# A change to a kernel

A Trainium2 kernel in raw Bass. Each change is traced through the code before it is run; then its result is given, and at the end why.

## The inputs

From the reference program:

~~~python
D_MODEL = 1024
BATCH = 1
SEQ = 512
DEPTH = 2
CHUNK = 64
N_MIXERS = 2
HEAD_SIZE = 64
N_HEADS = D_MODEL // HEAD_SIZE
D_FF = 4 * D_MODEL
CONV_WIDTH = 3
D_DECAY_LORA = 64
D_AAA_LORA = 64
D_MV_LORA = 32
D_GATE_LORA = 160
N_CONV_LAYERS = (DEPTH + 1) // 2
N_RWKV_LAYERS = DEPTH // 2
N_VRES = max(N_RWKV_LAYERS - 1, 0)
N_MOD = 6
NORM_EPS = 1e-6
GN_EPS = 64e-5
DEPTH_2 = 1
N_MEM = 256
RET_HEADS = 4
RET_DV = D_MODEL // 2 // RET_HEADS
RET_DK = RET_DV // 2
RET_QK_W = RET_HEADS * RET_DK
RET_V_W = RET_HEADS * RET_DV
DIFF_HEADS = 4
DIFF_DH = D_MODEL // 2 // DIFF_HEADS // 2
DIFF_DV = 2 * DIFF_DH
DIFF_QK_W = DIFF_HEADS * 2 * DIFF_DH
DIFF_V_W = DIFF_HEADS * DIFF_DV
MIX_W = RET_V_W + DIFF_V_W
IN_COLS = 2 * RET_QK_W + 2 * RET_V_W + 2 * DIFF_QK_W + DIFF_V_W
XATTN_HEADS = 4
XATTN_DH = D_MODEL // XATTN_HEADS
D_FF_2 = ((8 * D_MODEL // 3 + 127) // 128) * 128
RET_CHUNK = 128
Q_BLOCK = 128
ROPE_BASE = 10000.0
EPS = 1e-6
_drawn_inputs = setup_inputs
def setup_inputs(seed=0):
    out = dict(first_inputs(seed))
    for name, value in second_inputs(seed + 1).items():
        if name != "x":
            out[name + "_2"] = value
    return out
def setup_inputs(seed=0):
    import zlib
    import numpy as np
    out = dict(_drawn_inputs(seed))
    spreads = {}
    factors = {'rw_w1': 8.0,
     'rw_w2': 8.0,
     'rw_a0': 6.881,
     'rw_a1': 6.792,
     'rw_a2': 6.791,
     'rw_k_k': 2.892,
     'rw_ln_w': 6.559,
     'rw_ln_b': 8.0,
     'ffn1_norm_2': 6.202,
     'mix_norm_2': 3.218,
     'ret_out_norm_2': 8.0,
     'diff_lq1_2': 4.721,
     'diff_lk1_2': 8.0,
     'diff_out_norm_2': 25.355,
     'xattn_norm_2': 8.0,
     'mem_norm_2': 8.0,
     'ffn2_norm_2': 21.338,
     'final_norm_2': 8.016}
    for name, (base, spread) in spreads.items():
        noise = np.random.default_rng([zlib.crc32(name.encode()), seed]).standard_normal(out[name].shape)
        drawn = base * np.exp(spread * noise) if base else spread * noise
        out[name] = __import__('jax').numpy.asarray(drawn.astype(out[name].dtype))
    for name, factor in factors.items():
        out[name] = (out[name] * factor).astype(out[name].dtype)
    return out
~~~

## The kernel

This version passes the check below. Parts that the changes do not touch are left out, as marked.

~~~python
from contextlib import ExitStack
import math
from concourse import mybir
F32 = mybir.dt.float32
F32R = mybir.dt.float32r
U32 = mybir.dt.uint32
ALU = mybir.AluOpType
ACT = mybir.ActivationFunctionType
AX = mybir.AxisListType.X
MUL, ADD, SUB, MAXO = ALU.mult, ALU.add, ALU.subtract, ALU.max
VECS = ["g00", "g01", "g10", "g11", "final_g", "cw0", "cw1", "cw2",
        "mu0", "mu1", "mu2", "mu3", "mu4", "mu5", "w0", "a0", "k_k", "k_a", "r_k", "ln_w", "ln_b",
        "ffn1_norm", "mix_norm", "xattn_norm", "mem_norm", "ffn2_norm", "final_norm",
        "ret_norm", "diff_norm"]
VOFF = {n: 8 * i for i, n in enumerate(VECS)}
NRAW = 4
NSPLIT = 3
# ... lines 18 to 28 stand in the diff
KIND = {n: k for n, k, _, _ in PROJ}
BLOCKS = {n: nb for n, _, nb, _ in PROJ}
DEPTH_K = {n: kc for n, _, _, kc in PROJ}
# ... lines 32 to 40 left out
WANT = pieces()
FIRST = {}
LAST = {}
for _u, _p in enumerate(WANT):
    FIRST.setdefault(_p[0], _u)
    LAST[_p[0]] = _u
HALT = FIRST["gw2"]
WHOLE = [u for n in ("da1", "ga1", "da2", "gb1") for u in range(FIRST[n], LAST[n] + 1)]
SPLIT = [u for u in range(len(WANT)) if u not in WHOLE]
# ... lines 50 to 55 stand in the diff
        if kind == "m":
            mms = [(a, k0 + i, i) for i in range(n)]
            ended = [a] if k0 + n == DEPTH_K[name] else []
        else:
# ... lines 60 to 66 stand in the diff
        self.sems = sems
        self.value = {}
        self.counted = False
# ... lines 70 to 73 left out
    def up(self, sem, *events, by=1):
        self.count[sem] += by
        for e in events:
            self.value[e] = (self.sems[sem], self.count[sem])
        return self.sems[sem], by
    def at(self, *event):
        return self.value[event] if self.counted else (None, 0)
# ... lines 81 to 84 left out
    def wait_ge(self, sem, value):
        if self.eng is not None and self.passed.get(sem.name, 0) < value:
            self.passed[sem.name] = value
            self.eng.wait_ge(sem, value)
class Counted:
    def then_inc(self, sem, by):
        return self
# ... lines 92 to 96 left out
class Banks:
    def __init__(self):
        self.place = {}
# ... lines 100 to 102 left out
        self.before = {}
        self.held = set()
    def take(self, key, hold=False):
# ... lines 106 to 111 left out
        earlier, self.before[b], self.place[key] = self.before.get(b), key, b
        return b, earlier
    def take_two(self, key, hold=False):
# ... lines 115 to 118 left out
        earlier = [self.before[i] for i in (b, b + 1) if i in self.before]
        self.before[b] = self.before[b + 1] = key
        self.place[key] = b
# ... lines 122 to 127 stand in the diff
SC = -math.exp(-0.5)
LAMBDA_INIT = 0.8 - 0.6 * math.exp(-0.3 * 0)
MIXES = [(3, 0), (1, "d"), (4, "a"), (5, "g"), (2, 0), (0, 1)]
MIXED = [t + f for f in range(8) for t in (8, 16)] + list(range(24, 32))
# ... lines 132 to 134 left out
    at = [[] for _ in range(25)]
# ... lines 136 to 145 left out
    for hf, i in enumerate([10, 14]):
# ... lines 147 to 206 left out
    at = [[] for _ in range(30)]
# ... lines 208 to 232 left out
    at[13] = [("inverse", "ret")] + at[13] + [("spread", "ret", 0), ("spread", "ret", 1)]
    at[14] += [("spread", "ret", 2), ("spread", "ret", 3)]
    at[17] += [("root", "diff"), ("inverse", "diff")]
    at[18] = [("spread", "diff", hh) for hh in range(3)] + at[18] + [("out", 2)]
    at[19] += [("out", 3), ("out", 4), ("root", "last")]
    at[20] = [("inverse", "last")] + at[20] + [("out", 5), ("out", 6)]
# ... lines 239 to 250 left out
    at = [[] for _ in range(20)]
# ... lines 252 to 263 left out
RESIDUAL = {"cw_out": ("x0", "c", "m0"), "mw2_0a": ("c", "c2", None), "mw2_0b": ("c2", "r", "r"),
            "w_o": ("back", "m", "m1"), "mw2_1a": ("m", "m2", None), "mw2_1b": ("m2", "fg", "fg"),
            "f1d": ("f1", "at", "at"), "w_out": ("at", "xa", "xa"), "wo": ("xa", "f2", "f2"),
            "f2d": ("f2", "end", "end")}
# ... lines 268 to 270 left out
def build(nc, D, out):
    ctx = ExitStack()
    with ctx:
# ... lines 274 to 281 left out
        S = Signals({n: ctx.enter_context(nc.semaphore("s_" + n)) for n in names})
        B = Banks()
        ps = ctx.enter_context(nc.psum_tensor("ps", [128, 8, 512], F32))
        X = sb("X", [128, 8, 512])
        GH = sb("GH", [128, 2, 512])
        vec = sb("vec", [128, 8 * len(VECS)])
        ident = sb("ident", [128, 128])
        bones = sb("bones", [128, 128])
        cen = sb("cen", [128, 128])
        ones = sb("ones", [128, 128])
# ... lines 292 to 295 left out
        coef = sb("coef", [128, 8])
# ... lines 297 to 302 left out
        r4 = sb("r4", [128, 8])
# ... lines 304 to 307 left out
        RG = SQ + 8192
        WK = RG + 40960
# ... lines 310 to 312 left out
        sqt = [sqa[:, 0], sqa[:, 1]]
        acc, rstd = sqa[:, 2], sqa[:, 3]
        raw_ = at_("raw", RG, [128, NRAW, 1024])
        WHs = at_("WHs", RG + 16384, [128, NSPLIT, 1024], F32R)
        WLs = at_("WLs", RG + 16384 + 4096 * NSPLIT, [128, NSPLIT, 1024], F32R)
        HH = at_("HH", WK, [128, 8, 512], F32R)
        HL = at_("HL", WK + 16384, [128, 8, 512], F32R)
        HID = at_("HID", WK + 32768, [128, 2, 22, 512], F32R)
        tmp_ = at_("tmp", WK + 122880, [128, 4, 512])
        cbc = at_("cbc", WK + 131072, [128, 1024])[:, :]
        ada = at_("ada", WK + 98304, [128, NADA, 1024])
        ada1 = at_("ada1", WK + 32768, [128, 16, 1024])
        HM = at_("HM", WK + 32768, [128, 2, 16, 512], F32R)
        cvt = at_("cvt", WK + 49152, [128, 2 * 528 + 2 * 512])
        HP = at_("HP", WK, [128, 8 * 513])
        MX = [[at_("M%d%s" % (i, n), WK + 16416 + 32768 * i + 16384 * j, [128, 8, 512], F32R) for j, n in enumerate("HL")]
# ... lines 329 to 354 left out
        H8 = HP[:, 0:4096].rearrange("p (f t) -> p f t", t=512)
        L, R = LR[:, 0], LR[:, 1]
        K, V, A = KVA[:, 0], KVA[:, 1], KVA[:, 2]
        one = eps6[:, 0:1]
# ... lines 359 to 382 left out
        mA, mR, m1 = [over(msk[:, 64 * i:64 * i + 64], 4) for i in (0, 1, 3)]
# ... lines 384 to 396 left out
        half = lambda u: slice(64 * u, 64 * u + 64)
# ... lines 398 to 410 left out
        hm = lambda k: (HM[:, 0, k], HM[:, 1, k])
        hid = lambda k: (HID[:, 0, k], HID[:, 1, k])
        xm = lambda i: (lambda k: (MX[i][0][:, k], MX[i][1][:, k]))
        def vc(name, f, w=1):
            return vec[:, VOFF[name] + f:VOFF[name] + f + w]
        def md(layer, j, f):
            u = layer * 48 + j * 8 + f
            return mod[:, u:u + 1]
        def gate(name, m):
            g = GATE[name]
            return md(*g, m) if isinstance(g, tuple) else g
        def gains(name):
            return fg1 if GAINS[name] == "fg1" else vc(GAINS[name], 0, 8)
        def taken(*key):
            return ps[:, B.place[key]]
# ... lines 426 to 429 left out
        def pe_program(pe, on):
            def bank(*key, hold=False):
                b, earlier = B.take(key, hold)
                if earlier is not None:
                    on.wait_ge(*S.at("free", *earlier))
                return ps[:, b]
# ... lines 436 to 450 left out
            def spread(tag, col=0, part="rb"):
                o = bank(part, tag)
                on.wait_ge(*S.at("rec", tag))
                for c in range(col, col + 4):
                    w = r4[:, c:c + 1].to_broadcast([128, 128])
                    t = pe.matmul(o[:, 128 * (c - col):128 * (c - col) + 128], w, ident[:, :], start=True, stop=True)
                t.then_inc(*S.up("mm_norm", ("full", part, tag)))
            def norm(tag):
                total(tag)
                spread(tag)
                if tag in TWICE:
# ... lines 462 to 470 stand in the diff
                    for i, (m, k, c) in enumerate(mms):
                        if k == 0:
                            o[m] = bank(name, m, hold=True)[:, 0:n]
                        hi, lo = x(k)
                        w = slice(128 * c, 128 * c + 128)
                        on.wait_ge(*S.at(*high(ready(k))))
# ... lines 477 to 500 left out
                    for m in ended:
                        B.release((name, m))
                    if after:
                        after(u - FIRST[name])
            def turn(o, x, events, sem, cols=4):
# ... lines 506 to 526 stand in the diff
            norm("r")
            def raw(u):
                on.wait_ge(*S.at("raw", u))
                return raw_[:, u % NRAW]
# ... lines 531 to 574 left out
            def ready(c, f):
                on.wait_ge(*S.at("l", f))
                on.wait_ge(*S.at("a2", f))
                on.wait_ge(*S.at("K2", f))
                on.wait_ge(*S.at("R", f))
# ... lines 580 to 748 left out
            for x in SCAN:
# ... lines 750 to 765 left out
                if x[0] == "bonus" and x[2] == 1:
                    f = x[1]
                    on.wait_ge(*S.at("bn", f))
                    o = bank("bonus", f)
                    pe.matmul(o, bones[:, :], sqt[f % 2], start=True, stop=True).then_inc(*S.up("mm_scan", ("full", "bonus", f)))
                if x[0] == "group":
# ... lines 772 to 780 stand in the diff
            def norm_within(tag):
                def after(i):
# ... lines 783 to 944 left out
            def recall_in(first):
                def mid(i, place, places):
# ... lines 947 to 956 left out
        def act_program(act, on):
            weights = [0]
            warmed = [0]
            def ahead(u, limit):
                while weights[0] < min(u + AHEAD + 1, limit):
# ... lines 962 to 976 left out
                    act.activation(WHs[:, SLOT[v], 0:n], raw_[:, v % NRAW, 0:n], ACT.Copy).then_inc(*S.up("w_hi", ("hi", v)))
            def warm(func):
                i = warmed[0]
                warmed[0] += 1
                on.wait_ge(*S.at("eps"))
# ... lines 982 to 990 stand in the diff
                    for m in ended:
                        if evac:
                            evac(m)
            def root(tag):
                on.wait_ge(*S.at("full", "norm", tag))
                on.wait_ge(*S.at("eps"))
                act.activation(r4[:, 0:4], taken("norm", tag)[:, 0:4], ACT.Sqrt, scale=1.0 / 1024,
                               bias=one).then_inc(*S.up("a_norm", ("root", tag), ("free", "norm", tag)))
            def spread(tag, o=rstd):
                part = "rb2" if tag in TWICE else "rb"
                on.wait_ge(*S.at("full", part, tag))
                act.activation(o, taken(part, tag), ACT.Copy).then_inc(*S.up("a_norm", ("rstd", tag), ("free", part, tag)))
            def norm(tag):
                root(tag)
                spread(tag)
            def norm_within(tag):
                def after(i):
# ... lines 1008 to 1016 left out
            def residual(name):
                def evac(m):
                    _, to, tag = RESIDUAL[name]
                    if not tag:
                        return
                    if m == 0:
                        warm(ACT.Sqrt)
                    on.wait_ge(*S.at("X", to, m))
                    square(tag, m, X[:, m])
                    if name in GAINS:
                        act.activation(HH[:, m], X[:, m], ACT.Identity,
                                       scale=gains(name)[:, m:m + 1]).then_inc(*S.up("a_in", ("HH", tag, m)))
                    if name == "mw2_1b":
                        if m:
                            on.wait_ge(*S.at("acc2", m - 1))
                        act.activation(r1, X[:, m], ACT.Square, scale=vc("final_g", m)).then_inc(*S.up("a_norm", ("sq2", m)))
                return evac
            def shifted(tag, layer, j, f):
                on.wait_ge(*S.at("t", tag, f))
# ... lines 1036 to 1051 stand in the diff
            shifted("a", 0, 0, 0)
            spread("a")
            shifted("a", 0, 0, 1)
            ahead(-1, HALT)
            def conv(n):
                j, what = n // 3, n % 3
                if what == 0:
                    on.wait_ge(*S.at("full", "cw_in", n))
                    if j >= 2:
                        on.wait_ge(*S.at("u", j - 2))
                    act.activation(cg[j % 2], taken("cw_in", n), ACT.Copy).then_inc(*S.up("a_evac", ("cg", j), ("free", "cw_in", n)))
                if what == 2:
# ... lines 1064 to 1070 stand in the diff
                    if m >= 4:
                        on.wait_ge(*S.at("mlo", name, m - 4))
                    act.activation(tmp_[:, m % 4], taken(name, m), ACT.Relu).then_inc(*S.up("a_evac", ("relu", name, m), ("free", name, m)))
                    on.wait_ge(*S.at("relu", name, m))
# ... lines 1075 to 1091 stand in the diff
                mu, i, f = *MIXES[t // 8], t % 8
                on.wait_ge(*S.at("hs", f))
                on.wait_ge(*S.at("omu"))
                if t // 8 == 4:
                    on.wait_ge(*S.at("used", LAST["wv"]))
                dst = ML[i][:, f] if t // 8 in (0, 4) else MW[i][:, f]
                act.activation(dst, H[:, f, 1:513], ACT.Identity,
                               scale=omu[:, 8 * mu + f:8 * mu + f + 1]).then_inc(*S.up("a_mix", ("mixa", t)))
# ... lines 1100 to 1124 left out
            def copied(name, key, dst):
                def evac(m):
# ... lines 1127 to 1145 left out
            def gated(j):
                def evac(m):
# ... lines 1148 to 1225 left out
            def group_norm(c, part):
# ... lines 1227 to 1233 left out
                if part == "root":
                    on.wait_ge(*S.at("full", "gsum", c))
                    act.activation(ur[:, 16 * c:16 * c + 16], taken("gsum", c)[:, 0:16], ACT.Sqrt, scale=1.0 / 64,
                                   bias=eps6[:, 1:2]).then_inc(*S.up("a_scan", ("gr", c), ("free", "gsum", c)))
# ... lines 1238 to 1264 left out
            for m in range(8):
                if m in (2, 4):
# ... lines 1267 to 1273 stand in the diff
                    root("fg")
                    on.wait_ge(*S.at("ms2"))
                    act.activation(r4[:, 4:8], r4[:, 4:8], ACT.Sqrt, scale=1.0 / 1024, bias=one).then_inc(*S.up("a_norm", ("root2",)))
                    warm(ACT.Sigmoid)
# ... lines 1278 to 1281 left out
            def ffn(n, tag):
# ... lines 1283 to 1287 left out
                def evac(m):
# ... lines 1289 to 1302 left out
            def attend(what, *x):
# ... lines 1304 to 1338 left out
                if what == "share":
# ... lines 1340 to 1344 left out
                    act.activation(EB[n % 5][0][:, 0:w], EB[n % 5][0][:, 0:w], ACT.Copy,
                                   scale=stat[:, 4 * e0 + 3:4 * e0 + 4]).then_inc(*S.up("a_attn", ("d0", n)))
# ... lines 1347 to 1381 left out
                if what == "msum":
                    on.wait_ge(*S.at("full", "norm", "mem"))
                    act.activation(r4[:, 0:2], taken("norm", "mem")[:, 0:2], ACT.Sqrt, scale=1.0 / 1024,
                                   bias=one).then_inc(*S.up("a_norm", ("root", "mem"), ("free", "norm", "mem")))
# ... lines 1386 to 1450 left out
        def dve_program(dve, on):
            weights = [0]
            ada_next = [16]
            def ahead(u, limit):
                while weights[0] < min(u + AHEAD + 1, limit):
                    v = weights[0]
                    weights[0] += 1
                    if v in POOLED or v in WHOLE:
                        continue
                    s, n = SLOT[v], 128 * WANT[v][4]
# ... lines 1461 to 1469 stand in the diff
                    for m in ended:
                        if evac:
                            evac(m)
            def dot(u, tile):
                on.wait_ge(*S.at("ada", u))
                on.wait_ge(*S.at("cs", 1))
                dve.tensor_tensor_reduce(tile, tile, cbc, 1.0, 0.0, MUL, ADD, mod[:, u:u + 1]).then_inc(*S.up("v_mod", ("dot", u)))
                on.wait_ge(*S.at("dot", u))
            def ada_step(i=0):
# ... lines 1479 to 1486 left out
            def inverse(tag):
                on.wait_ge(*S.at("root", tag))
                dve.reciprocal(r4[:, 0:4], r4[:, 0:4]).then_inc(*S.up("v_norm", ("rec", tag)))
            def norm_within(tag):
                def after(i):
# ... lines 1492 to 1499 left out
                    dve.tensor_copy(acc[:, 0:n], sqt[0][:, 0:n]).then_inc(*S.up("v_norm", ("acc", tag, f)))
                else:
                    on.wait_ge(*S.at("acc", tag, f - 1))
                    dve.tensor_tensor(acc[:, 0:n], acc[:, 0:n], sqt[f % 2][:, 0:n], ADD).then_inc(*S.up("v_norm", ("acc", tag, f)))
            def residual(name):
                def evac(m):
                    of, to, tag = RESIDUAL[name]
# ... lines 1507 to 1524 left out
                            dve.tensor_copy(acc2, r1).then_inc(*S.up("v_norm", ("acc2", m)))
                        else:
                            on.wait_ge(*S.at("acc2", m - 1))
                            dve.tensor_tensor(acc2, acc2, r1, ADD).then_inc(*S.up("v_norm", ("acc2", m)))
# ... lines 1529 to 1533 left out
                dve.scalar_tensor_tensor(out=dst, in0=X[:, f], scalar=scalar, in1=taken("rb", tag) if at_once else rstd, op0=MUL,
                                         op1=MUL).then_inc(*S.up("v_norm", ("t", tag, f), *free))
            def shifted_by_norm(tag, f):
                if f >= 2:
                    on.wait_ge(*S.at("HL", tag, f - 2))
                scaled(tag, f, sqt[f % 2], coef[:, f:f + 1])
            def shifted(tag, layer, j, f):
                on.wait_ge(*S.at("HH", tag, f))
                dve.scalar_tensor_tensor(out=HL[:, f], in0=sqt[f % 2], scalar=md(layer, j, f), in1=HH[:, f].bitcast(F32), op0=ADD,
                                         op1=SUB).then_inc(*S.up("v_in", ("HL", tag, f)))
            def coefficients(tag, layer, j, gname):
                on.wait_ge(*S.at("mod", 6 * layer + j))
                on.wait_ge(*S.at("mod", 6 * layer + j + 1))
                dve.scalar_tensor_tensor(out=coef[:, 0:8], in0=mod[:, layer * 48 + (j + 1) * 8:layer * 48 + (j + 2) * 8], scalar=1.0,
                                         in1=vc(gname, 0, 8), op0=ADD, op1=MUL).then_inc(*S.up("v_mod", ("coef", tag)))
                on.wait_ge(*S.at("coef", tag))
# ... lines 1550 to 1552 left out
            def first_sum(f, g, done):
                on.wait_ge(*S.at("sq", "a", g))
                on.wait_ge(*done)
                dve.tensor_tensor(H8[:, f], H8[:, f], H8[:, g], ADD).then_inc(*S.up("v_norm", ("acc", "a", g)))
            def first_dot(u):
                on.wait_ge(*S.at("vec"))
                dot(u, ada1[:, u])
                if u < 8:
                    dve.tensor_tensor(mod[:, u:u + 1], mod[:, u:u + 1], adab[:, u:u + 1], ADD).then_inc(*S.up("v_mod", ("col", u)))
                else:
                    on.wait_ge(*S.at("gb"))
                    f = u - 8
                    dve.scalar_tensor_tensor(out=coef[:, f:f + 1], in0=mod[:, u:u + 1], scalar=vc("g00", f), in1=oka[:, f:f + 1], op0=MUL,
                                             op1=ADD).then_inc(*S.up("v_mod", ("coef", "a", f)))
# ... lines 1567 to 1572 stand in the diff
                shifted("a", 0, 0, f)
                if f < 7:
                    first_dot(1 + f)
# ... lines 1576 to 1587 stand in the diff
            first_dot(8)
# ... lines 1589 to 1597 stand in the diff
                if what == 0 and j == 0:
                    on.wait_ge(*S.at("full", "cw_in", 0))
                    for u in uu:
                        dve.memset(u[:, 0:2], 0.0).then_inc(*S.up("v_evac", ("upad",)))
                if what == 1:
# ... lines 1603 to 1616 left out
                    dve.scalar_tensor_tensor(out=cv[c], in0=uu[i][:, 2:514], scalar=vc("cw2", j), in1=cv[c], op0=MUL,
                                             op1=ADD).then_inc(*S.up("v_evac", ("z", j)))
                if what == 2:
                    on.wait_ge(*S.at("full", "cw_in", n))
                    on.wait_ge(*S.at("z", j))
                    dve.tensor_tensor(cv[c], cv[c], taken("cw_in", n), MUL).then_inc(*S.up("v_evac", ("zb", j), ("free", "cw_in", n)))
# ... lines 1623 to 1629 stand in the diff
                    on.wait_ge(*S.at("mhi", name, m))
                    dve.tensor_tensor(x, x, x, MUL).then_inc(*S.up("v_evac", ("t2", name, m)))
                    on.wait_ge(*S.at("t2", name, m))
                    dve.tensor_tensor(HM[:, 1, m], x, HM[:, 0, m].bitcast(F32), SUB).then_inc(*S.up("v_in", ("mlo", name, m)))
# ... lines 1634 to 1655 stand in the diff
            dve.memset(H[:, :, 0:1], 0.0).then_inc(*S.up("v_mix", ("pad",)))
            for i in range(6):
                dve.tensor_scalar(omu[:, 8 * i:8 * i + 8], vc("mu%d" % i, 0, 8), -1.0, 1.0, MUL, ADD).then_inc(*S.up("v_mix", ("omu",)))
            dve.tensor_scalar(oka[:, :], vc("k_a", 0, 8), -1.0, 1.0, MUL, ADD).then_inc(*S.up("v_mix", ("oka",)))
# ... lines 1660 to 1688 left out
            def copied(name, key, dst):
                def evac(m):
                    if m % 2 == 0:
                        on.wait_ge(*S.at("full", name, m))
                        dve.tensor_copy(dst[:, m], taken(name, m)).then_inc(*S.up("v_evac", (key, m), ("free", name, m)))
# ... lines 1694 to 1887 left out
            for n in range(9):
                if n in (3, 5):
                    ahead(FIRST["w_o"] - 2 + n // 2, len(WANT))
                if n < 8:
                    on.wait_ge(*S.at("G", n))
                    on.wait_ge(*S.at("o", 3, n // 4 * 4))
                    dve.tensor_tensor(YT[:, n], YT[:, n], K[:, n], MUL).then_inc(*S.up("v_evac", ("og", n)))
# ... lines 1895 to 1901 stand in the diff
            mlp(1)
            def norms_within(i):
                ra, rb = r4[:, 0:4], r4[:, 4:8]
                if i == 0:
                    inverse("fg")
                    on.wait_ge(*S.at("rec", "fg"))
                    dve.tensor_tensor(rb, ra, ra, MUL).then_inc(*S.up("v_norm", ("rr",)))
                    on.wait_ge(*S.at("rr"))
                    on.wait_ge(*S.at("full", "norm", "fg2"))
                    dve.tensor_tensor(rb, rb, taken("norm", "fg2")[:, 0:4], MUL).then_inc(*S.up("v_norm", ("ms2",), ("free", "norm", "fg2")))
# ... lines 1912 to 1914 left out
                    dve.tensor_tensor(rb, rb, ra, MUL).then_inc(*S.up("v_norm", ("rec", "fg2")))
# ... lines 1916 to 1920 left out
            def ffn(n, tag):
# ... lines 1922 to 1927 left out
                    dve.tensor_tensor(pr[i], pr[i], pr[i - 1], MUL).then_inc(*S.up("v_evac", ("h3", n, j)))
                    on.wait_ge(*S.at("hhi", n, j))
                    dve.tensor_tensor(HID[:, 1, j], pr[i], HID[:, 0, j].bitcast(F32), SUB).then_inc(*S.up("v_in", ("hlo", n, j)))
                def evac(m):
# ... lines 1932 to 1938 left out
                    dve.tensor_tensor(pr[2 * (j % 4) + e], taken(name, m), rstd, MUL).then_inc(*S.up("v_evac", ("pr", n, j, e), ("free", name, m)))
# ... lines 1940 to 2048 left out
                    dve.tensor_tensor(MNs[:, 1, f], MEM[:, f], MNs[:, 0, f].bitcast(F32), SUB).then_inc(*S.up("v_in", ("mnlo", f)))
# ... lines 2050 to 2068 left out
                    dve.tensor_tensor(HL[:, f], sqt[f % 2], HH[:, f].bitcast(F32), SUB).then_inc(*S.up("v_in", ("HL", "xa", f)))
# ... lines 2070 to 2152 left out
        def sp_program(sp, on):
            def weights(first, last):
                for v in range(first, last):
                    name, kind, a, k, n = WANT[v]
                    if KIND[name] in "efg":
                        name, a = (name + "_m", a - WIDE[KIND[name]]) if kind == "m" else (name + "_k", a)
                    src = D[name][a, k] if kind != "m" else D[name][a, :, 128 * k:128 * (k + n)]
                    if v >= NRAW and not HALT <= v < HALT + NRAW:
                        on.wait_ge(*S.at("used" if v - NRAW in WHOLE else "lo", v - NRAW))
                    sp.dma_start(raw_[:, v % NRAW, 0:128 * n], src).then_inc(*S.up("w_raw%d" % (v % NRAW), ("raw", v), by=16))
# ... lines 2163 to 2177 stand in the diff
            weights(HALT, HALT + NRAW)
            on.wait_ge(*S.at("Y", 3, 1))
            sp.dma_start(X[:, :, :], D["x_keep"]).then_inc(*S.up("x_in", ("X", "back", 7), by=16))
            a, m = FIRST["w_in"] + AHEAD + NRAW, FIRST["w_out"] + AHEAD + NRAW
# ... lines 2182 to 2207 left out
def kernel(**inp):
# ... lines 2209 to 2305 left out
    arrays, D = {}, {}
# ... lines 2307 to 2309 left out
        D[n] = nc.dram_tensor("in_" + n, v.shape, mb.dt.from_np(v.dtype), kind="ExternalInput").ap()
    D["x_keep"] = nc.dram_tensor("x_keep", (128, 8, 512), mb.dt.float32, kind="Internal").ap()
# ... lines 2312 to 2316 left out
~~~

## The check

Each version is built for the chip and then run in the instruction-level simulator with its race detector on. The run must end, and the outputs must be finite and agree with the reference within bounds. A version can fail by a data race, a semaphore race, a deadlock, NaN or inf, wrong values, a read of memory that it has not written, or a refusal by the build. The simulator fills memory that was never written with NaN and refuses most reads of bytes that still belong to an earlier tile.

## Change 1, to the kernel above

~~~diff
--- before.py
+++ after.py
@@ -18,11 +18,11 @@
 NADA = 6
 AHEAD = 2
 PROJ = [("cw_in", "e", 24, 8), ("cw_out", "m", 8, 8),
-        ("mw1_0a", "e", 16, 8), ("mw2_0a", "m", 8, 16), ("mw1_0b", "m", 16, 8), ("mw2_0b", "m", 8, 16),
+        ("mw1_0a", "f", 16, 8), ("mw2_0a", "m", 8, 16), ("mw1_0b", "m", 16, 8), ("mw2_0b", "m", 8, 16),
         ("wv", "g", 8, 8), ("da1", "m", 1, 8), ("ga1", "m", 1, 8), ("da2", "k", 8, 1), ("gb1", "m", 1, 8),
         ("wk", "g", 8, 8), ("wr", "g", 8, 8),
         ("gw2", "k", 8, 2), ("w_o", "g", 8, 8),
-        ("mw1_1a", "e", 16, 8), ("mw2_1a", "m", 8, 16), ("mw1_1b", "m", 16, 8), ("mw2_1b", "m", 8, 16),
+        ("mw1_1a", "f", 16, 8), ("mw2_1a", "m", 8, 16), ("mw1_1b", "m", 16, 8), ("mw2_1b", "m", 8, 16),
         ("f1gu", "f", 44, 8), ("f1d", "m", 8, 22),
         ("w_in", "f", 24, 8), ("w_out", "g", 8, 8), ("wkv", "m", 16, 8), ("wq", "m", 8, 8), ("wo", "g", 8, 8),
         ("f2gu", "f", 44, 8), ("f2d", "m", 8, 22)]
@@ -50,6 +50,7 @@
 SLOT = {u: (i - SPLIT.index(HALT)) % NSPLIT for i, u in enumerate(SPLIT)}
 EARLIER = {u: SPLIT[i - NSPLIT] for i, u in enumerate(SPLIT) if i >= NSPLIT and not HALT <= u < HALT + NSPLIT}
 POOLED = range(FIRST["w_in"] + 8, LAST["w_in"] + 1)
+TOKENS = [slice(0, 256), slice(256, 512)]
 def steps(name):
     for u in range(FIRST[name], LAST[name] + 1):
         _, kind, a, k0, n = WANT[u]
@@ -60,7 +61,7 @@
             mms = [(a * n + i, k0, i) for i in range(n)]
             ended = [m for m, _, _ in mms] if k0 == DEPTH_K[name] - 1 else []
         yield u, mms, ended
-TWICE = ("a", "m0", "r", "m1")
+TWICE = ("a", "r")
 HIGH = {"HL": "HH", "zlo": "zhi", "mlo": "mhi", "xlo": "xhi", "oglo": "oghi", "hlo": "hhi", "olo": "ohi", "mnlo": "mnhi", "oxlo": "oxhi"}
 class Signals:
     def __init__(self, sems):
@@ -122,6 +123,8 @@
         if hold:
             self.held |= {b, b + 1}
         return b, earlier
+    def forget(self, key):
+        self.before.pop(self.place[(key,)])
     def release(self, key, n=1):
         for i in range(n):
             self.held.discard(self.place[key] + i)
@@ -462,9 +465,75 @@
                     spread(tag, 0, "rb2")
             def high(key):
                 return (HIGH[key[0]], *key[1:])
-            def dense(name, x, ready, n=512, after=None, mid=None):
-                o = {}
-                for u, mms, ended in steps(name):
+            def total_half(tag, hf):
+                o = bank("norm", tag, hf)
+                cs = (2 * hf, 2 * hf + 1)
+                on.wait_ge(*S.at("acc", tag, 6, hf))
+                for c in cs:
+                    pe.matmul(o[:, c:c + 1], acc[:, 128 * c:128 * c + 128], ones[:, 0:1], start=c == cs[0], stop=False)
+                on.wait_ge(*S.at("sq", tag, 7, hf))
+                for c in cs:
+                    t = pe.matmul(o[:, c:c + 1], sqt[1][:, 128 * c:128 * c + 128], ones[:, 0:1], start=False, stop=c == cs[1])
+                t.then_inc(*S.up("mm_norm", ("full", "norm", tag, hf)))
+            def spread_half(tag, hf):
+                o = bank("rb", tag, hf)
+                on.wait_ge(*S.at("rec", tag, hf))
+                for i in range(2):
+                    w = r4[:, 2 * hf + i:2 * hf + i + 1].to_broadcast([128, 128])
+                    t = pe.matmul(o[:, 128 * i:128 * i + 128], w, ident[:, :], start=True, stop=True)
+                t.then_inc(*S.up("mm_norm", ("full", "rb", tag, hf)))
+            def halves(name, x, ready, tag, then):
+                last, first, o = list(steps(name))[-2:], list(steps(then))[:3], {}
+                def ending(u, mms, hf, mid=None):
+                    for i, (m, k, c) in enumerate(mms):
+                        if mid and i == mid[0]:
+                            mid[1](tag, 0)
+                        hi, lo = (v[:, TOKENS[hf]] for v in x(k))
+                        d, w, s = o[m, hf][:, 0:256], slice(128 * c, 128 * c + 128), SLOT[u]
+                        on.wait_ge(*S.at("hi", u))
+                        on.wait_ge(*S.at(*ready(k)))
+                        pe.matmul(d, WHs[:, s, w], hi, start=i == 0, stop=False)
+                        pe.matmul(d, WHs[:, s, w], lo, start=False, stop=False)
+                        on.wait_ge(*S.at("lo", u))
+                        t = pe.matmul(d, WLs[:, s, w], hi, start=False, stop=i == 7)
+                    t.then_inc(*S.up("mm_dense", ("full", name, m, hf), *([("used", u)] if hf else [])))
+                def beginning(u, mms, hf):
+                    s, ts = SLOT[u], TOKENS[hf]
+                    on.wait_ge(*S.at("hi", u))
+                    for m, k, c in mms:
+                        if k == 0 and hf == 0:
+                            o[m] = bank(then, m, hold=True)
+                        on.wait_ge(*S.at("HH", tag, k, hf))
+                        pe.matmul(o[m][:, ts], WHs[:, s, 128 * c:128 * c + 128], HH[:, k, ts], start=k == 0 and hf == 0, stop=False)
+                    on.wait_ge(*S.at("lo", u))
+                    for m, k, c in mms:
+                        pe.matmul(o[m][:, ts], WLs[:, s, 128 * c:128 * c + 128], HH[:, k, ts], start=False, stop=False)
+                    on.wait_ge(*S.at("HL", tag, k, hf))
+                    for m, k, c in mms:
+                        t = pe.matmul(o[m][:, ts], WHs[:, s, 128 * c:128 * c + 128], HL[:, k, ts], start=False, stop=False)
+                    if hf:
+                        t.then_inc(*S.up("mm_dense", ("used", u)))
+                for hf in range(2):
+                    for u, mms, _ in last:
+                        m = mms[0][0]
+                        o[m, hf] = bank(name, m, hf, hold=hf == 1)
+                        if hf == 0:
+                            ending(u, mms, 0)
+                ending(*last[0][:2], 1, (4, total_half))
+                ending(*last[1][:2], 1, (0, spread_half))
+                beginning(*first[0][:2], 0)
+                for _, mms, _ in last:
+                    B.release((name, mms[0][0], 1))
+                total_half(tag, 1)
+                beginning(*first[1][:2], 0)
+                spread_half(tag, 1)
+                beginning(*first[2][:2], 0)
+                for u, mms, _ in first:
+                    beginning(u, mms, 1)
+                return o
+            def dense(name, x, ready, n=512, after=None, mid=None, part=slice(None), o=None):
+                o = o or {}
+                for u, mms, ended in list(steps(name))[part]:
                     s = SLOT[u]
                     apart = WANT[u][1] == "k" and not ended
                     on.wait_ge(*S.at("hi", u))
@@ -506,21 +575,24 @@
                 for j in range(cols):
                     t = pe.transpose(o[:, 128 * j:128 * j + 128], x(j), ident[:, :])
                 t.then_inc(*S.up(sem, *events))
-            o = bank("norm", "a")
+            o, idle = bank("norm", "a"), bank("idle")
             on.wait_ge(*S.at("ones"))
-            for f, done in ((0, ("acc", "a", 3)), (4, ("acc", "a", 6)), (7, ("sq", "a", 7))):
+            for f, done, n in ((0, ("acc", "a", 3), 18), (4, ("acc", "a", 7), 8)):
+                for _ in range(n):
+                    pe.matmul(idle[:, 0:128], ones[:, :], ones[:, :], start=True, stop=True)
                 on.wait_ge(*S.at(*done))
                 for c in range(4):
-                    t = pe.matmul(o[:, c:c + 1], H8[:, f, 128 * c:128 * c + 128], ones[:, 0:1], start=f == 0 and c == 0, stop=f == 7 and c == 3)
+                    t = pe.matmul(o[:, c:c + 1], H8[:, f, 128 * c:128 * c + 128], ones[:, 0:1], start=f == 0 and c == 0, stop=f == 4 and c == 3)
             t.then_inc(*S.up("mm_norm", ("full", "norm", "a")))
             on.wait_ge(*S.at("tables"))
             spread("a")
             spread("a", 0, "rb2")
+            B.forget("idle")
             dense("cw_in", h, lambda k: ("HL", "a", k))
-            dense("cw_out", hm, lambda k: ("zlo", k))
+            dense("cw_out", hm, lambda k: ("zlo", k), part=slice(0, -2))
+            o = halves("cw_out", hm, lambda k: ("zlo", k), "m0", "mw1_0a")
             for layer in (0,):
-                norm("m0")
-                dense("mw1_0a", h, lambda k: ("HL", "m0", k))
+                dense("mw1_0a", h, lambda k: ("HL", "m0", k), part=slice(3, None), o=o)
                 dense("mw2_0a", hm, lambda k: ("mlo", "mw1_0a", k))
                 dense("mw1_0b", h, lambda k: ("HL", "m0", k))
                 dense("mw2_0b", hm, lambda k: ("mlo", "mw1_0b", k))
@@ -772,9 +844,9 @@
                     group(*x[1:])
                 if x[0] == "through":
                     through(*x[1:])
-            dense("w_o", xm(0), lambda k: ("oglo", k))
-            norm("m1")
-            dense("mw1_1a", h, lambda k: ("HL", "m1", k))
+            dense("w_o", xm(0), lambda k: ("oglo", k), part=slice(0, -2))
+            o = halves("w_o", xm(0), lambda k: ("oglo", k), "m1", "mw1_1a")
+            dense("mw1_1a", h, lambda k: ("HL", "m1", k), part=slice(3, None), o=o)
             dense("mw2_1a", hm, lambda k: ("mlo", "mw1_1a", k))
             dense("mw1_1b", h, lambda k: ("HL", "m1", k))
             dense("mw2_1b", hm, lambda k: ("mlo", "mw1_1b", k))
@@ -982,9 +1054,9 @@
                 if i:
                     on.wait_ge(*S.at("warm", i - 1))
                 act.activation(st[:, 7:8], eps6[:, 0:1], func).then_inc(*S.up("a_warm", ("warm", i)))
-            def dense(name, evac=None, after=None):
+            def dense(name, evac=None, after=None, part=slice(None)):
                 limit = HALT if FIRST[name] < HALT else len(WANT)
-                for u, _, ended in steps(name):
+                for u, _, ended in list(steps(name))[part]:
                     ahead(u, limit)
                     if after:
                         after(u - FIRST[name])
@@ -1036,16 +1108,55 @@
                 if tag == "a":
                     on.wait_ge(*S.at("col", f))
                 act.activation(HH[:, f], sqt[f % 2], ACT.Identity, bias=md(layer, j, f)).then_inc(*S.up("a_in", ("HH", tag, f)))
+            def halves(name, layer):
+                to, tag = RESIDUAL[name][1:]
+                p, limit = FIRST["mw1_%da" % layer], HALT if layer == 0 else len(WANT)
+                def squared(f, hf):
+                    on.wait_ge(*S.at("acc", tag, f - 2))
+                    on.wait_ge(*S.at("X", to, f, hf))
+                    act.activation(sqt[f % 2][:, TOKENS[hf]], X[:, f, TOKENS[hf]], ACT.Square).then_inc(*S.up("a_norm", ("sq", tag, f, hf)))
+                def rooted(hf):
+                    cs = slice(2 * hf, 2 * hf + 2)
+                    on.wait_ge(*S.at("full", "norm", tag, hf))
+                    act.activation(r4[:, cs], taken("norm", tag, hf)[:, cs], ACT.Sqrt, scale=1.0 / 1024,
+                                   bias=one).then_inc(*S.up("a_norm", ("root", tag, hf), ("free", "norm", tag, hf)))
+                def shifted_half(f, hf):
+                    on.wait_ge(*S.at("t", tag, f, hf))
+                    act.activation(HH[:, f, TOKENS[hf]], sqt[f % 2][:, TOKENS[hf]], ACT.Identity,
+                                   bias=md(layer, 3, f)).then_inc(*S.up("a_in", ("HH", tag, f, hf), ("HH", tag, f)))
+                def factors(hf):
+                    on.wait_ge(*S.at("t", tag, 0, hf))
+                    act.activation(rstd[:, TOKENS[hf]], taken("rb", tag, hf)[:, 0:256],
+                                   ACT.Copy).then_inc(*S.up("a_norm", ("rstd", tag, hf), ("rstd", tag), ("free", "rb", tag, hf)))
+                ahead(p - 2, limit)
+                squared(6, 0)
+                squared(7, 0)
+                rooted(0)
+                squared(6, 1)
+                shifted_half(0, 0)
+                factors(0)
+                ahead(p - 1, limit)
+                shifted_half(1, 0)
+                squared(7, 1)
+                ahead(p, limit)
+                shifted_half(2, 0)
+                rooted(1)
+                shifted_half(0, 1)
+                factors(1)
+                shifted_half(1, 1)
+                shifted_half(2, 1)
+                ahead(p + 1, limit)
+                for f in (3, 4):
+                    shifted(tag, layer, 3, f)
             def first_square(f):
                 on.wait_ge(*S.at("X", "x0", f // 2 * 2 + 1))
                 act.activation(H8[:, f], X[:, f], ACT.Square).then_inc(*S.up("a_norm", ("sq", "a", f)))
-            for f in range(4):
+            warm(ACT.Sigmoid)
+            for f in range(8):
                 first_square(f)
             on.wait_ge(*S.at("cb"))
             act.activation(sqt[0], cbc[:, 0:512], ACT.Sigmoid).then_inc(*S.up("a_norm", ("csig", 0)))
             act.activation(sqt[1], cbc[:, 512:1024], ACT.Sigmoid).then_inc(*S.up("a_norm", ("csig", 1)))
-            for f in range(4, 8):
-                first_square(f)
             warm(ACT.Sqrt)
             root("a")
             ahead(-2, HALT)
@@ -1064,7 +1175,7 @@
                     on.wait_ge(*S.at("zb", j))
                     act.activation(HM[:, 0, j], cv[j % 4], ACT.Copy).then_inc(*S.up("a_evac", ("zhi", j)))
             dense("cw_in", conv, lambda i: shifted("a", 0, 0, i + 2) if i < 6 else None)
-            dense("cw_out", residual("cw_out"))
+            dense("cw_out", residual("cw_out"), part=slice(0, -2))
             def hidden(name):
                 def evac(m):
                     on.wait_ge(*S.at("full", name, m))
@@ -1075,17 +1186,13 @@
                     act.activation(HM[:, 0, m], tmp_[:, m % 4], ACT.Square).then_inc(*S.up("a_evac", ("mhi", name, m)))
                 return evac
             def mlp(layer):
-                warm(ACT.Sqrt)
-                root("m%d" % layer)
-                shifted("m%d" % layer, layer, 3, 0)
-                spread("m%d" % layer)
-                for f in range(1, 3):
-                    shifted("m%d" % layer, layer, 3, f)
+                halves(("cw_out", "w_o")[layer], layer)
                 def within(i):
-                    if i < 5:
-                        shifted("m%d" % layer, layer, 3, i + 3)
+                    if i < 6:
+                        shifted("m%d" % layer, layer, 3, i + 2)
                 for half in "ab":
-                    dense("mw1_%d%s" % (layer, half), hidden("mw1_%d%s" % (layer, half)), within if half == "a" else None)
+                    dense("mw1_%d%s" % (layer, half), hidden("mw1_%d%s" % (layer, half)), within if half == "a" else None,
+                          slice(3, None) if half == "a" else slice(None))
                     dense("mw2_%d%s" % (layer, half), residual("mw2_%d%s" % (layer, half)))
             mlp(0)
             def mix_first(t):
@@ -1267,7 +1374,7 @@
                     ahead(FIRST["w_o"] - 2 + m // 2, len(WANT))
                 on.wait_ge(*S.at("og", m))
                 act.activation(MX[0][0][:, m], YT[:, m], ACT.Copy).then_inc(*S.up("a_in", ("oghi", m)))
-            dense("w_o", residual("w_o"))
+            dense("w_o", residual("w_o"), part=slice(0, -2))
             mlp(1)
             def norms_within(i):
                 if i == 0:
@@ -1461,9 +1568,9 @@
                     on.wait_ge(*S.at("hi", v))
                     dve.tensor_tensor(WLs[:, s, 0:n], raw_[:, v % NRAW, 0:n], WHs[:, s, 0:n].bitcast(F32),
                                       SUB).then_inc(*S.up("w_lo", ("lo", v)))
-            def dense(name, evac=None, after=None):
+            def dense(name, evac=None, after=None, part=slice(None)):
                 limit = HALT if FIRST[name] < HALT else len(WANT)
-                for u, _, ended in steps(name):
+                for u, _, ended in list(steps(name))[part]:
                     ahead(u, limit)
                     if after:
                         after(u - FIRST[name])
@@ -1567,6 +1674,8 @@
             def first(f):
                 on.wait_ge(*S.at("coef", "a", f))
                 shifted_by_norm("a", f)
+                if f < 2:
+                    ahead(f - 2, HALT)
                 if f < 7:
                     first_dot(9 + f)
                 on.wait_ge(*S.at("col", f))
@@ -1576,12 +1685,13 @@
             first_sum(0, 1, S.at("sq", "a", 0))
             first_sum(0, 2, S.at("acc", "a", 1))
             first_sum(0, 3, S.at("acc", "a", 2))
+            first_sum(4, 5, S.at("sq", "a", 4))
+            first_sum(4, 6, S.at("acc", "a", 5))
+            first_sum(4, 7, S.at("acc", "a", 6))
             for i in range(2):
                 on.wait_ge(*S.at("csig", i))
                 dve.tensor_tensor(cbc[:, 512 * i:512 * i + 512], cbc[:, 512 * i:512 * i + 512], sqt[i],
                                   MUL).then_inc(*S.up("v_mod", ("cs", i)))
-            first_sum(4, 5, S.at("sq", "a", 4))
-            first_sum(4, 6, S.at("acc", "a", 5))
             on.wait_ge(*S.at("vec"))
             dve.scalar_tensor_tensor(out=oka[:, :], in0=adab[:, 8:16], scalar=1.0, in1=vc("g00", 0, 8), op0=ADD,
                                      op1=MUL).then_inc(*S.up("v_mod", ("gb",)))
@@ -1589,9 +1699,7 @@
             inverse("a")
             first_dot(0)
             first(0)
-            ahead(-2, HALT)
             first(1)
-            ahead(-1, HALT)
             def conv(n):
                 j, what = n // 3, n % 3
                 c, i = j % 4, j % 2
@@ -1623,7 +1731,62 @@
                     on.wait_ge(*S.at("zhi", j))
                     dve.tensor_tensor(HM[:, 1, j], cv[c], HM[:, 0, j].bitcast(F32), SUB).then_inc(*S.up("v_in", ("zlo", j)))
             dense("cw_in", conv, lambda i: first(i + 2) if i < 6 else ada_step())
-            dense("cw_out", residual("cw_out"), ada_step)
+            dense("cw_out", residual("cw_out"), ada_step, slice(0, -2))
+            def halves(name, layer):
+                of, to, tag = RESIDUAL[name]
+                p, limit = FIRST["mw1_%da" % layer], HALT if layer == 0 else len(WANT)
+                def evict(m, hf):
+                    on.wait_ge(*S.at("full", name, m, hf))
+                    x = X[:, m, TOKENS[hf]]
+                    done = [("X", to, m, hf), ("X", to, m), ("free", name, m, hf)]
+                    dve.scalar_tensor_tensor(out=x, in0=taken(name, m, hf)[:, 0:256], scalar=gate(name, m), in1=x, op0=MUL,
+                                             op1=ADD).then_inc(*S.up("v_evac", *done))
+                def add_half(hf):
+                    on.wait_ge(*S.at("sq", tag, 6, hf))
+                    on.wait_ge(*S.at("acc", tag, 5))
+                    a = acc[:, TOKENS[hf]]
+                    dve.tensor_tensor(a, a, sqt[0][:, TOKENS[hf]], ADD).then_inc(*S.up("v_norm", ("acc", tag, 6, hf)))
+                def inverse_half(hf):
+                    on.wait_ge(*S.at("root", tag, hf))
+                    r = r4[:, 2 * hf:2 * hf + 2]
+                    dve.reciprocal(r, r).then_inc(*S.up("v_norm", ("rec", tag, hf)))
+                def scaled_half(f, hf):
+                    on.wait_ge(*(S.at("rstd", tag, hf) if f else S.at("full", "rb", tag, hf)))
+                    if f == 2:
+                        on.wait_ge(*S.at("HL", tag, 0, hf))
+                    r = rstd[:, TOKENS[hf]] if f else taken("rb", tag, hf)[:, 0:256]
+                    dve.scalar_tensor_tensor(out=sqt[f % 2][:, TOKENS[hf]], in0=X[:, f, TOKENS[hf]], scalar=coef[:, f:f + 1], in1=r, op0=MUL,
+                                             op1=MUL).then_inc(*S.up("v_norm", ("t", tag, f, hf)))
+                def low(f, hf):
+                    on.wait_ge(*S.at("HH", tag, f, hf))
+                    dve.scalar_tensor_tensor(out=HL[:, f, TOKENS[hf]], in0=sqt[f % 2][:, TOKENS[hf]], scalar=md(layer, 3, f),
+                                             in1=HH[:, f, TOKENS[hf]].bitcast(F32), op0=ADD,
+                                             op1=SUB).then_inc(*S.up("v_in", ("HL", tag, f, hf), ("HL", tag, f)))
+                ahead(p - 2, limit)
+                evict(6, 0)
+                add_half(0)
+                evict(7, 0)
+                coefficients(tag, layer, 3, "g%d1" % layer)
+                inverse_half(0)
+                evict(6, 1)
+                add_half(1)
+                scaled_half(0, 0)
+                low(0, 0)
+                scaled_half(1, 0)
+                ahead(p - 1, limit)
+                evict(7, 1)
+                low(1, 0)
+                scaled_half(2, 0)
+                ahead(p, limit)
+                low(2, 0)
+                inverse_half(1)
+                for f in range(3):
+                    scaled_half(f, 1)
+                    low(f, 1)
+                ahead(p + 1, limit)
+                shifted_by_norm(tag, 3)
+                shifted_by_norm(tag, 4)
+                shifted(tag, layer, 3, 3)
             def hidden(name):
                 def evac(m):
                     x = tmp_[:, m % 4]
@@ -1634,22 +1797,17 @@
                 return evac
             def mlp(layer, after=None):
                 tag = "m%d" % layer
-                inverse(tag)
-                coefficients(tag, layer, 3, "g%d1" % layer)
-                shifted_by_norm(tag, 0)
-                shifted(tag, layer, 3, 0)
-                shifted_by_norm(tag, 1)
-                shifted_by_norm(tag, 2)
-                shifted(tag, layer, 3, 1)
+                halves(("cw_out", "w_o")[layer], layer)
                 def within(i):
-                    if i < 5:
-                        shifted_by_norm(tag, i + 3)
                     if i < 6:
-                        shifted(tag, layer, 3, i + 2)
+                        shifted_by_norm(tag, i + 2)
+                    if i < 7:
+                        shifted(tag, layer, 3, i + 1)
                     elif after:
                         after(i)
                 for half in "ab":
-                    dense("mw1_%d%s" % (layer, half), hidden("mw1_%d%s" % (layer, half)), within if half == "a" else after)
+                    dense("mw1_%d%s" % (layer, half), hidden("mw1_%d%s" % (layer, half)), within if half == "a" else after,
+                          slice(3, None) if half == "a" else slice(None))
                     dense("mw2_%d%s" % (layer, half), residual("mw2_%d%s" % (layer, half)), after)
             mlp(0, ada_step)
             on.wait_ge(*S.at("full", "norm", "r"))
@@ -1895,7 +2053,7 @@
                 if n:
                     on.wait_ge(*S.at("oghi", n - 1))
                     dve.tensor_tensor(MX[0][1][:, n - 1], YT[:, n - 1], MX[0][0][:, n - 1].bitcast(F32), SUB).then_inc(*S.up("v_in", ("oglo", n - 1)))
-            dense("w_o", residual("w_o"))
+            dense("w_o", residual("w_o"), None, slice(0, -2))
             on.wait_ge(*S.at("vec"))
             dve.tensor_tensor(fg1, vc("final_g", 0, 8), vc("ffn1_norm", 0, 8), MUL).then_inc(*S.up("v_norm", ("fg1",)))
             on.wait_ge(*S.at("fg1"))
@@ -2163,15 +2321,14 @@
             for i in range(4):
                 b = slice(2 * i, 2 * i + 2)
                 sp.dma_start(X[:, b, :], D["xT"][:, b, :]).then_inc(*S.up("x_first%d" % i, ("X", "x0", 2 * i + 1), by=16))
-                if i == 1:
-                    sp.dma_start(cbc, D["cb"]).then_inc(*S.up("c_in", ("cb",), by=16))
+            sp.dma_start(cbc, D["cb"]).then_inc(*S.up("c_in", ("cb",), by=16))
             sp.dma_start(adab[:, :], D["adab"]).then_inc(*S.up("const_in", by=16))
             sp.dma_start(vec[:, :], D["vec"]).then_inc(*S.up("const_in", ("vec",), by=16))
             for f in range(8):
                 for u in (8 + f, f):
                     sp.dma_start(ada1[:, u], D["adaw"][u]).then_inc(*S.up("ada_first%d" % u, ("ada", u), by=16))
-                if 1 <= f <= NRAW:
-                    weights(f - 1, f)
+                if f < NRAW:
+                    weights(f, f + 1)
             weights(NRAW, HALT)
             for hf in range(2):
                 on.wait_ge(*S.at("T", 3, hf, 4))
~~~

### Trace

1. Hunks in order.
- `PROJ`: `mw1_0a` and `mw1_1a` change kind "e" to "f", which alters how many leading blocks are done k by k.
- `TOKENS` is new, `TWICE` loses m0 and m1, and `Banks.forget` is new.
- PE: `total_half`, `spread_half` and `halves` are new. They touch banks (name,6..7,hf), norm and rb per half, `sqt`, `acc`, `r4`, `HH`, `HL` and the weight slots. `dense` gains `part` and `o`.
- PE start: an "idle" bank with 18+8 dummy matmuls, and sums from `H8[0]` and `H8[4]` only.
- PE around w_o gets the same split.
- ACT: `halves`, `within` shifted by one, all eight squares before the sigmoids, an extra `warm`.
- DVE: `first_sum(4,7)`, `ahead` moved into `first`, `halves`, `within`, fewer `ada_step` calls.
- SP: `cb` comes after all of X, and weights start one f earlier.

2. First norm. `first_sum(4, 7, S.at("acc","a",6))` waits for ("sq","a",7) and raises ("acc","a",7). PE waits for exactly that before reading `H8[:, 4]`. `H8[0]` holds 0..3 and `H8[4]` holds 4..7, so eight squares are summed. `start` is true at f=0, c=0 and `stop` at f=4, c=3. Columns 1..3 are first written with their bits cleared by the first start, and they overwrite. The sum is right.

3. Idle bank. Does `forget` use the right key? `bank("idle")` takes the tuple ("idle",), and `forget` pops `place[(key,)]`, the same tuple. Only norm, idle, rb and rb2 are taken by then. No other engine reads it, and the next writer is PE, whose matmuls complete in order. `ones` is awaited first. Closed.

4. Start-up deadlock? DVE `first(0)`: t 0, then `ahead(-2)` needs hi 0, which ACT issues right after `root("a")`. `first(1)`: `ahead(-1)` needs hi 1, which ACT issues after its `shifted(...,1)`. That needs t 1, just produced, and col 1, from `first_dot(1)` in `first(0)`. SP sends raw 0 and 1 without waits. No cycle.

5. Half norm, PE against DVE and ACT. Unit 6, half 0 ends with ("full",name,6,0). DVE `evict(6,0)` gives X. ACT `squared(6,0)` waits for acc 4, the last reader of `sqt[0]`. `add_half(0)` needs acc 5. The body of DVE `residual` is left out, so whether `evac(5)` raises acc 5 or only acc 4 cannot be seen. The old `total` needed acc 6 and sq 7, which fits either form. This stays open.

6. The cycle question. PE emits both hf 0 units, then half of unit 6 hf 1, then waits for acc 6 0 and sq 7 0. DVE reaches these with `evict(6,0)`, `add_half(0)`, `evict(7,0)`, none of which needs hf 1. Then `rooted(0)`, `inverse_half(0)` and `spread_half(0)` before unit 7 hf 1. DVE `evict(6,1)` waits for a product issued earlier. `beginning(first[0],0)` needs HL 0 0 and lo p. DVE `ahead(p - 2)` supplied lo p, and `low(0,0)` comes before `evict(7,1)`. `total_half(1)` needs sq 7 1: DVE runs `ahead(p-1)` first, needing hi p+1 from ACT's `ahead(p - 1)`, which needs used p-2, raised by unit 6 hf 1. No circle.

7. Later slots. With `NSPLIT` 3, unit p+2 needs used p-1, raised by unit 7 hf 1. Unit p+3 needs used p, raised by `beginning(first[0],1)`, which needs only HH and HL 0 1. Both engines call `ahead(p + 1)` after the third upper half. Closed.

8. `sqt` reuse. `scaled_half(0,0)` follows full rb 0, hence full norm 0 and acc 6 0. ACT `squared(6,1)` writes the other 256 columns. `scaled_half(1,0)` writes the low half of `sqt[1]`, which PE finished for full norm 0. `squared(7,1)` writes the upper half. `scaled_half(2,0)` waits for HL 0 0. `scaled_half(1,1)` comes after rb 1, after PE read sqt[1] upper. `scaled_half(2,1)` waits for HL 0 1. `shifted_by_norm(3)` waits for ("HL",tag,1), whose recorded count is that of the later half, and 4 waits for HL 2. All ordered.

9. PSUM accumulation. `beginning` starts only at k=0, hf=0. The Trainium skill's PSUM page says a first matmul clears the whole bank's bits, so the upper 256 columns, first written with `start` false, overwrite. `dense(part=slice(3,None), o=o)` adds k=3..7 over 512 columns onto bits that are set. In `total_half` column c=1 or 3 is handled the same way.

10. Bank collisions. (name,6,0) and (name,6,1) are different banks, so DVE may read one while PE writes the other. The rb bank is read by DVE in `scaled_half(0,hf)`, then by ACT `factors`, which waits for ("t",tag,0,hf). The free is raised by ACT, after both reads. Held banks are two plus the wide blocks of kind "f". `WIDE` is left out, and up to six fit. Norm and rb of half 0 free themselves without needing `beginning`.

11. Does early HL overwrite operands in layer 1? `HL` starts at WK+16384 and `MX[0][0]` at WK+16416, so they overlap. `low(0,0)` writes WK+16384..17408 while unit 7 hf 1 may still run. That unit reads upper tokens, for k=0 WK+17440..18464: disjoint. Lower-token readers finished before full name 7 0. `low(1,0)` writes WK+18432..19456, touching the last 32 bytes of k=0, but it comes after `evict(7,1)`, which waits for ("full",name,7,1). The order holds. `HH` ends at WK+16384, below MX. In layer 0 `HM` begins at WK+32768, where HL ends.

12. `within` indices. Halves do HH 0..4 and HL 0..3. DVE at i=3,4,5 scales 5,6,7 and at i=3..6 lowers 4..7. ACT shifts 5,6,7. Unit 7 needs HL 7, issued at i=6. `scaled` for f≥3 uses `rstd`, whose event covers half 1. Complete.

13. Fewer `ada_step` calls. Coefficients m0 need columns 24..39; `ada_next` starts at 16, so that is 24 dots. `cw_in` gives at least 18 calls (24 units, i≥6, if all 8 blocks were wide) and `cw_out` now six: at least 24 if one call does one column. Just enough. `ada_step` itself is left out. The rest of layer 0 offers more than enough for the remaining 56.

14. Legality. DVE half evictions read one PSUM input plus SBUF. `reciprocal` on `r4` is ordered by root and rec. The new ACT operands are in SBUF or PSUM, all fp32 but `HH`, which is F32R.

15. Forecast. No fault was found in printed lines. The riskiest access is `low(1,0)` over `MX[0][0]`, closed by `evict(7,1)` waiting for ("full",name,7,1). Open remainders are the acc 5 event, the width of "f" and the pace of `ada_step`. A pass is expected.

Verdict before the run: it passes the check (chance of passing: 80 in 100).

### Result

The version passed the check. It also gave the right result on a Trainium2 chip.

## Why change 1 passed

A near version failed with a data race:

~~~text
PsumBankConflict: PSUM bank conflict (core 0): PE WRITE(ps) and the earlier DVE READ(ps) both use PSUM bank 2, partitions 0-31, and nothing orders them: the earlier instruction is DVE instruction #224 and engine PE is only synchronized with DVE instructions through #217.
[cut]
~~~

From that version to this one:

~~~diff
--- before.py
+++ after.py
@@ -490,5 +490,5 @@
                             mid[1](tag, 0)
                         hi, lo = (v[:, TOKENS[hf]] for v in x(k))
-                        d, w, s = o[m][:, TOKENS[hf]], slice(128 * c, 128 * c + 128), SLOT[u]
+                        d, w, s = o[m, hf][:, 0:256], slice(128 * c, 128 * c + 128), SLOT[u]
                         on.wait_ge(*S.at("hi", u))
                         on.wait_ge(*S.at(*ready(k)))
@@ -514,12 +514,15 @@
                     if hf:
                         t.then_inc(*S.up("mm_dense", ("used", u)))
-                for u, mms, _ in last:
-                    o[mms[0][0]] = bank(name, mms[0][0], hold=True)
-                    ending(u, mms, 0)
+                for hf in range(2):
+                    for u, mms, _ in last:
+                        m = mms[0][0]
+                        o[m, hf] = bank(name, m, hf, hold=hf == 1)
+                        if hf == 0:
+                            ending(u, mms, 0)
                 ending(*last[0][:2], 1, (4, total_half))
                 ending(*last[1][:2], 1, (0, spread_half))
                 beginning(*first[0][:2], 0)
                 for _, mms, _ in last:
-                    B.release((name, mms[0][0]))
+                    B.release((name, mms[0][0], 1))
                 total_half(tag, 1)
                 beginning(*first[1][:2], 0)
@@ -1736,6 +1739,6 @@
                     on.wait_ge(*S.at("full", name, m, hf))
                     x = X[:, m, TOKENS[hf]]
-                    done = [("X", to, m, hf)] + ([("X", to, m), ("free", name, m)] if hf else [])
-                    dve.scalar_tensor_tensor(out=x, in0=taken(name, m)[:, TOKENS[hf]], scalar=gate(name, m), in1=x, op0=MUL,
+                    done = [("X", to, m, hf), ("X", to, m), ("free", name, m, hf)]
+                    dve.scalar_tensor_tensor(out=x, in0=taken(name, m, hf)[:, 0:256], scalar=gate(name, m), in1=x, op0=MUL,
                                              op1=ADD).then_inc(*S.up("v_evac", *done))
                 def add_half(hf):
~~~

The easiest place to break was the pair of token halves of one output block. PE starts half 1 of block 6 while DVE may still be evicting half 0. `o[m, hf] = bank(name, m, hf, hold=hf == 1)` gives each half its own bank. `evict` reads `taken(name, m, hf)[:, 0:256]` and raises `("free", name, m, hf)`, for which `bank` waits before that bank is taken again.

The near version took one bank per block: `bank(name, mms[0][0], hold=True)`, with `o[m][:, TOKENS[hf]]` for each half. The columns were disjoint, but PE took no bank for half 1, so no free wait was made, and `ending(..., 1, ...)` has no wait for `evict(6, 0)` before its first matmuls of block 6. Its message says so: PE writes bank 2, DVE instruction #224 has read it, and PE is synchronized only through #217. The message does not name the block; `evict(6, 0)` is the likely reader.

The deciding rule stands in the message and on the Trainium skill's PSUM page: two engines must be ordered per bank and 32-partition quadrant, and disjoint columns do not help. That page reports an error and wrong data for such a collision. The near version's chip behaviour is not run.

The trace in hindsight. The forecast was right. Step 10 decided it: "different banks, so DVE may read one while PE writes the other". It took this from the distinct keys; the body of `Banks.take` is left out, and it did not cite the free wait in `bank`, which covers reuse. Step 15 ranked `low(1,0)` as riskiest instead; that overlap of 32 bytes, 18432 to 18464 past WK, recounts correctly and is closed as stated. Steps 5, 10 and 13 rested on left-out lines: the `residual` body, `WIDE` and `ada_step`. The pass settles those doubts for this build: acc 5 is raised, the held banks fit (2 plus at most 6 of 8), and the calls of `ada_step` suffice, though the pass does not show how many there are.

To carry over. When an output tile is split so that one engine evicts the first part while PE writes the second, check that the parts lie in different PSUM banks, or that a wait orders the read before the write. Disjoint columns of one bank are not enough.
